# A change to a kernel

A Trainium2 kernel in raw Bass. Each change is traced through the code before it is run; then its result is given, and at the end why.

## The inputs

From the reference program:

~~~python
D_MODEL = 1024
BATCH = 1
SEQ = 1024
DEPTH = 1
DEC_BATCH = 8
DEC_SEQ = 1
PAST_LEN = 2048
PAGE_SIZE = 128
N_HEADS = 8
HEAD_DIM = 64
ATTN_WIDTH = N_HEADS * HEAD_DIM
IDX_HEADS = 4
IDX_DIM = 64
TOPK_MAX = 256
QUERY_BLOCK = 128
ROPE_THETA = 500000.0
ROPE_FRACTION = 4
CHUNK = 128
GMLP_GROUPS = 4
GMLP_WIDTH = D_MODEL // 2
N_GROUPS = 4
EXPERTS_PER_GROUP = 8
EXPERT_DIM = D_MODEL // 4
TOP_K_IN_GROUP = 2
LN_EPS = 1e-5
DEEPNORM_ALPHA = (2 * DEPTH) ** 0.25
DEEPNORM_BETA = (8 * DEPTH) ** -0.25
NEG_INF = -1e30
kernel_name = 'hybrid_dsa_gmlp_hmoe_decode_step'
~~~

The reference program's inputs, by name, type and shape:

~~~text
x_prompt: float32 [1, 1024, 1024]
x_sample: float32 [8, 1, 1024]
cache_k: float32 [160, 128, 8, 64]
cache_v: float32 [160, 128, 8, 64]
cache_kidx: float32 [160, 128, 64]
page_table: int32 [8, 16]
w_in: float32 [1024, 4932]
gate_bias: float32 [2, 1024]
ln_v_g: float32 [512]
ln_v_b: float32 [512]
w_spatial: float32 [4, 128, 128]
b_spatial: float32 [4, 128]
w_branch_a: float32 [512, 1024]
w_branch_b: float32 [512, 1024]
w_o: float32 [1024, 1024]
ln1_g: float32 [1024]
ln1_b: float32 [1024]
w_router_group: float32 [1024, 4]
b_router_group: float32 [4]
w_router_expert: float32 [4, 1024, 8]
b_router_expert: float32 [4, 8]
w_expert_gate: float32 [4, 8, 1024, 256]
w_expert_up: float32 [4, 8, 1024, 256]
w_expert_down: float32 [4, 8, 256, 1024]
ln2_g: float32 [1024]
ln2_b: float32 [1024]
~~~

## The kernel

This version passes the check below. Parts that the changes do not touch are left out, as marked.

~~~python
from contextlib import ExitStack
import numpy as np
import concourse.bass as bass
from concourse import mybir
F32 = mybir.dt.float32
BF16 = mybir.dt.bfloat16
I32 = mybir.dt.int32
U32 = mybir.dt.uint32
ALU = mybir.AluOpType
ACT = mybir.ActivationFunctionType
AX = mybir.AxisListType
P = 128
D = 1024
KC = D // P
SEQ = 1024
N_SAMPLE = 8
NT = SEQ // P
TILES = NT + 1
TOK = TILES * P
HEADS = 8
# ... lines 21 to 38 left out
ALPHA = 2.0 ** 0.25
EPS = 1e-5
class Chain:
    def __init__(self, eng, sem, start=0):
        self.eng, self.sem, self.n = eng, sem, start
    def __call__(self, ins, wait=True):
# ... lines 45 to 48 left out
def project_and_score(nc, ins, outs, keep):
    BH = N_SAMPLE * IDX_HEADS
    PAIRS = N_SAMPLE // 2
    FEW = 32
    with nc.cleanup_on_exit(), ExitStack() as ctx:
        def sb(name, shape, dt=F32):
            return ctx.enter_context(nc.sbuf_tensor(name, shape, dt))
        def sem(name):
            return nc.alloc_semaphore(name)
        ident, wi, score, score_s, x_all, early = (keep[n] for n in ("ident", "wi", "score", "score_s", "x_all", "early"))
# ... lines 59 to 76 left out
        ps = ctx.enter_context(nc.psum_tensor("ps_front", [P, 8, 512], F32))
        TURN, DOT = 2, 4
# ... lines 79 to 82 left out
        x_in = [sem(f"x_in{t}") for t in range(NT)]
# ... lines 84 to 104 left out
        summed = sem("heads_summed")
        units = [(t, p) for t in range(TOPK // P, NT) for p in range(IDX_HEADS // 2)]
# ... lines 107 to 130 left out
        def _(sp):
            def load_x(t):
                sp.dma_start(x_all[:, :, t * P:(t + 1) * P], ins["x_tiles"][t]).then_inc(x_in[t], 16)
            sp.dma_start(x_few[:], ins["x_tiles"][NT, :, :, 0:FEW]).then_inc(few_in, 16)
            for k in range(KC):
# ... lines 136 to 138 left out
                if k == KC - 2:
                    sp.dma_start(rot[:], ins["rot"]).then_inc(const_in, 16)
                    sp.dma_start(ident[:], ins["ident"]).then_inc(const_in, 16)
            load_x(1)
            sp.dma_start(cap[:], ins["causal_cap"]).then_inc(const_in, 16)
            for t in range(2, NT):
                load_x(t)
            sp.dma_start(x_all[:, :, SEQ:], ins["x_tiles"][NT, :, :, 0:N_SAMPLE]).then_inc(rest_in, 16)
# ... lines 147 to 152 left out
            for t in range(NT):
# ... lines 154 to 163 left out
                if t == NT - 2:
# ... lines 165 to 167 left out
            sp.wait_ge(acc_full, 1 + 4 * NT)
            for k in range(KC // 2, KC):
                sp.dma_start(keep["w_uv"](k), ins["w_uv"][:, k, :]).then_inc(keep["w_uv_in"][k], 16)
            for j in range(2):
                sp.wait_ge(stored[j], 48 * NT // 2)
# ... lines 173 to 176 left out
        def _(pe):
# ... lines 178 to 205 left out
            def turn_few():
                pe.wait_ge(const_in, 48)
                pe.wait_ge(roped, 1)
                for n in range(AW // P):
                    mm = nc.tensor.transpose(ps[:, TURN, n * P:(n + 1) * P], zs[:, n * P:(n + 1) * P], ident[:])
                mm.then_inc(turned_full, 1)
            def turn(t):
                pe.wait_ge(roped, t + 2)
                for c, heads in enumerate((range(2 * HEADS, ROPE_HEADS + 1, 2), range(0, HEADS, 2), range(HEADS, 2 * HEADS, 2))):
# ... lines 215 to 217 left out
                    for n, h in enumerate(heads):
                        mm = nc.tensor.transpose(ps[:, TURN + no % 2, n * P:(n + 1) * P],
                                                 z[t % 2][:, h * HD:(h + 2) * HD], ident[:])
                    mm.then_inc(turned_full, 1)
            def pick():
                pe.wait_ge(turned_read, 1)
                pe.wait_ge(acc_read, AFTER_FEW + 4)
                for h, to in ((h, to) for h in range(IDX_HEADS) for to in (0, HD)):
                    half = (h % 2) * HD
                    mm = nc.tensor.matmul(ps[to:to + HD, WI_BANK, h * N_SAMPLE:(h + 1) * N_SAMPLE], ident[:, half:half + HD],
                                          qki[:, h // 2, SEQ:SEQ + N_SAMPLE], start=True, stop=True)
                mm.then_inc(picked, 1)
            def turn_wi():
                pe.wait_ge(diag_ready, 3)
                nc.tensor.transpose(ps[0:BH, FEW_BANK, 0:N_SAMPLE], wi_rows[:].rearrange("a b h -> a (b h)"),
                                    ident[0:N_SAMPLE, 0:N_SAMPLE]).then_inc(wi_turned, 1)
# ... lines 234 to 270 left out
            for t in range(1, NT):
# ... lines 272 to 293 left out
            turn(NT - 1)
# ... lines 295 to 297 left out
        def _(act):
            def read_first():
# ... lines 300 to 306 left out
                nc.scalar.mul(wi[0:N_SAMPLE, TILES - 1, :], ps[0:N_SAMPLE, WI_BANK, 0:IDX_HEADS],
                              HD ** -0.5 * IDX_HEADS ** -0.5).then_inc(acc_read, 1)
            def read(t, g):
# ... lines 310 to 318 left out
                elif g == 2:
                    nc.scalar.copy(z[t % 2][:, 2 * AW:ROPE_HEADS * HD],
                                   ps[:, bank, 0:W_QKVI - IDX0 - IDX_HEADS]).then_inc(acc_read, 1)
                    nc.scalar.mul(wi[:, t, :], ps[:, bank, W_QKVI - IDX0 - IDX_HEADS:W_QKVI - IDX0],
# ... lines 323 to 325 left out
            def rectify(n):
                width = (units[n][0] + 1) * P
                for e in range(2):
                    u = 2 * n + e
                    act.wait_ge(dots, u + 1)
                    if n >= 1:
                        act.wait_ge(summed, u - 1)
                    banks = ps[:, DOT + 2 * e:DOT + 2 * e + 2, :].rearrange("p b c -> p (b c)")
                    nc.scalar.activation(relu[e][:, 0:width], banks[:, 0:width], ACT.Relu).then_inc(rectified, 1)
# ... lines 335 to 341 left out
            for t in range(NT):
# ... lines 343 to 362 left out
        def _(dve):
            step = Chain(dve, dve_step)
            def rotate(rows, heads, t):
# ... lines 366 to 374 left out
                step(nc.vector.tensor_tensor(x2, part[2], part[3], ALU.add))
# ... lines 376 to 397 left out
            def make_diagonals():
# ... lines 399 to 407 left out
                nc.vector.tensor_tensor(wi_rows[:], ident[0:N_SAMPLE, 0:N_SAMPLE].unsqueeze(2).to_broadcast(spread),
# ... lines 409 to 412 left out
            def sum_heads(n):
# ... lines 414 to 416 left out
                for e in range(2):
# ... lines 418 to 422 left out
                    else:
                        dve.wait_ge(summed, u)
                        last = nc.vector.scalar_tensor_tensor(s, r, weight, s, ALU.mult, ALU.add)
                    last.then_inc(summed, 1)
                if p == 1:
                    dve.wait_ge(summed, 2 * n + 2)
# ... lines 429 to 434 left out
            for t in range(1, NT):
# ... lines 436 to 448 left out
            read_turned(NT - 1)
# ... lines 450 to 471 left out
def choose_keys_and_gate(nc, ins, outs, keep, scratch):
    with nc.cleanup_on_exit(), ExitStack() as ctx:
        def sb(name, shape, dt=F32):
            return ctx.enter_context(nc.sbuf_tensor(name, shape, dt))
        def sem(name):
            return nc.alloc_semaphore(name)
        ident, score, score_s = keep["ident"], keep["score"], keep["score_s"]
# ... lines 479 to 497 left out
        N_SEARCH = NT - TOPK // P + 1
# ... lines 499 to 516 left out
        ps = ctx.enter_context(nc.psum_tensor("ps_gate", [P, 8, 512], F32))
        U, V, MIX, TURN = 0, 1, 2, 3
        FEW_BANK, FEW_SQUARES, FEW, QUARTER = 4, 5, 32, GW // 2
# ... lines 520 to 550 left out
        def _(sp):
# ... lines 552 to 560 left out
            sp.wait_ge(uv_full, 1 + NT * 2)
# ... lines 562 to 583 left out
        def _(pe):
# ... lines 585 to 609 left out
            def turn(i):
# ... lines 611 to 614 left out
                for g in range(GROUPS):
                    mm = nc.tensor.transpose(ps[:, TURN, g * P:g * P + n], u[i % 2][0:n, g * P:(g + 1) * P], ident[0:n, 0:n])
# ... lines 617 to 623 left out
            def last_mix(at, which):
# ... lines 625 to 627 left out
                if (at, which) == (1, 0):
                    turn(LAST)
                    pe.wait_ge(uv_read, 2 * NT)
# ... lines 631 to 654 left out
            for g in range(PAGES):
                nc.tensor.transpose(ps[:, MIX, g * N_SAMPLE:(g + 1) * N_SAMPLE], score_s[:, g * P:(g + 1) * P],
                                    ident[0:N_SAMPLE, 0:N_SAMPLE])
            nc.tensor.transpose(ps[0:1, MIX, 256:256 + N_SAMPLE], score_s[:, PAST:PAST + 1],
                                ident[0:N_SAMPLE, 0:N_SAMPLE]).then_inc(place_turned, 1)
# ... lines 660 to 670 left out
        def _(act):
            act.sem_inc(gates_read, 6)
            def read_few():
# ... lines 674 to 677 left out
                squares, stats, v = ps[0:N_SAMPLE, FEW_SQUARES, :], stat[0][0:N_SAMPLE, :], vb[0][0:N_SAMPLE, :]
                act.wait_ge(few_step, 4)
                nc.scalar.activation(squares, v, ACT.Copy, accum_out=stats[:, 0:1]).then_inc(few_step, 1)
                act.wait_ge(few_step, 5)
                nc.scalar.mul(stats[:, 1:2], stats[:, 0:1], -1.0 / GW).then_inc(few_step, 1)
                act.wait_ge(few_step, 6)
                nc.scalar.activation(squares, v, ACT.Square, bias=stats[:, 1:2], accum_out=stats[:, 2:3]).then_inc(few_step, 1)
                act.wait_ge(few_step, 7)
                nc.scalar.mul(stats[:, 2:3], stats[:, 2:3], 1.0 / GW).then_inc(few_step, 1)
            def read_uv(i):
# ... lines 688 to 695 left out
                nc.scalar.activation(vb[j][:], ps[:, V, :], ACT.Copy, accum_out=stat[j][:, 0:1]).then_inc(act_step, 1)
                act.wait_ge(act_step, t * 3 + 1)
                nc.scalar.mul(stat[j][:, 1:2], stat[j][:, 0:1], -1.0 / GW).then_inc(act_step, 1)
# ... lines 699 to 701 left out
                nc.scalar.activation(ps[:, V, :], ps[:, V, :], ACT.Square, bias=stat[j][:, 1:2],
                                     accum_out=stat[j][:, 2:3]).then_inc(uv_read, 1)
                act.wait_ge(uv_read, t * 2 + 2)
                nc.scalar.mul(stat[j][:, 2:3], stat[j][:, 2:3], 1.0 / GW).then_inc(act_step, 1)
            def read_mix(i):
# ... lines 707 to 712 left out
                for g in range(GROUPS):
                    c = slice(g * P, (g + 1) * P)
                    if i == 0:
                        op = nc.scalar.activation(mixb[0:N_SAMPLE, c], vb[0][0:N_SAMPLE, c], ACT.Identity,
                                                  bias=b_sp[0:N_SAMPLE, 1, g:g + 1], scale=w00[0:N_SAMPLE, g:g + 1])
                    else:
                        op = nc.scalar.activation(mixb[:, c], ps[:, MIX, c], ACT.Identity, bias=b_sp[:, 0, g:g + 1])
# ... lines 720 to 733 left out
            with act.Fori(0, KC // 2) as i:
                for j in range(2):
                    for p, (c0, n) in enumerate(PIECES):
                        at = j * 3 + p
                        act.wait_ge(made_out[at % 2], i * 96 + at // 2 * 32)
                        for which in range(3):
                            wait_alone(act, gates_full, i * 18 + at * 3 + which + 1, idle[1])
                            src, to = ps[:, SETS[at % 2][which], 0:n], made[at % 2][:, which, 0:n]
                            if which < 2:
                                op = nc.scalar.activation(to, src, ACT.Sigmoid,
                                                          bias=gate_bias[:, which, bass.ds(i * 2 + j, 1)])
# ... lines 745 to 748 left out
        def _(pool):
# ... lines 750 to 752 left out
            def normalise(i):
# ... lines 754 to 760 left out
                step(nc.gpsimd.tensor_scalar(stats[:, 3:4], stats[:, 2:3], EPS, None, ALU.add))
                step(nc.gpsimd.tensor_tensor(stats[:, 3:4], stats[:, 3:4], minus_half[0:n, :], ALU.pow))
                step(nc.gpsimd.tensor_scalar(v, v, stats[:, 1:2], stats[:, 3:4], ALU.add, ALU.mult))
                step(nc.gpsimd.tensor_tensor(v, v, ln_v[0:n, 0, :], ALU.mult))
                nc.gpsimd.tensor_tensor(v, v, ln_v[0:n, 1, :], ALU.add).then_inc(normed, 1)
# ... lines 766 to 783 left out
        def _(dve):
            step = Chain(dve, taken)
            V = nc.vector
            mine = [score[t][:] for t in range(TOPK // P, NT)] + [score_s[:]]
            def column(tile, g, dt=F32):
                return tile[0:mine[g].shape[0], g:g + 1].bitcast(dt)
            def count_all(compare):
                at = 0
                for g, s in enumerate(mine):
                    n, width = s.shape
                    at += width
                    V.tensor_scalar(waste[0:n, at - width:at], s, column(bound, g), None, compare, ALU.add,
                                    accum_out=column(number, g)).then_inc(taken, 1)
# ... lines 797 to 825 left out
            step(V.tensor_scalar(room[:], number[:], -1.0, float(TOPK), ALU.mult, ALU.add))
            for g, s in enumerate(mine):
# ... lines 828 to 830 left out
                step(V.tensor_tensor_scan(tie_no, tie, tie, 0.0, ALU.add, ALU.max))
                step(V.scalar_tensor_tensor(tie_no, tie_no, column(room, g), tie, ALU.is_le, ALU.mult))
                step(V.scalar_tensor_tensor(s, s, column(bound, g), tie_no, ALU.is_gt, ALU.add))
                if g < len(mine) - 1:
                    step(V.tensor_scalar(s, s, -1.0, -NEG, ALU.add, ALU.mult))
            own = score_s[:, PAST:PAST + 1]
            cached = score_s[:, 0:PAST]
            step(nc.vector.tensor_tensor_scan(counted, cached, cached, 0.0, ALU.add, ALU.max))
            nc.vector.scalar_tensor_tensor(cached, counted, own, cached, ALU.add, ALU.mult).then_inc(placed, 1)
# ... lines 840 to 843 left out
            step(nc.vector.tensor_scalar(ids[:, :, :, 1], ids[:, :, :, 0], 0.0, part[:], ALU.mult, ALU.add))
# ... lines 845 to 858 left out
            step(nc.vector.scalar_tensor_tensor(rows_f[:], found[:, :, 0], float(P), found[:, :, 1], ALU.mult, ALU.add))
            step(nc.vector.tensor_copy(keep["rows"][:], rows_f[:]))
def attend(nc, ins, outs, keep, scratch):
# ... lines 862 to 864 left out
    with nc.cleanup_on_exit(), ExitStack() as ctx:
        def sb(name, shape, dt=F32):
            return ctx.enter_context(nc.sbuf_tensor(name, shape, dt))
        def sem(name):
            return nc.alloc_semaphore(name)
        ident, qT, kT, v, attnT = (keep[n] for n in ("ident", "qT", "kT", "v", "attnT"))
# ... lines 871 to 878 left out
        total = [sb(f"total{j}", [P, HEADS]) for j in range(2)]
# ... lines 880 to 888 left out
        ps = ctx.enter_context(nc.psum_tensor("ps_attn", [P, 8, 512], F32))
# ... lines 890 to 908 left out
        order = list(reversed(range(NT)))
# ... lines 910 to 962 left out
        def _(pe):
# ... lines 964 to 976 left out
            def turn_probs(n, c):
                for e in range(2):
# ... lines 979 to 983 left out
                    for k in range(pieces(n, c)):
                        mm = nc.tensor.transpose(ps[:, TURN + i % 2, k * P:(k + 1) * P],
                                                 probs[n % 2][:, e, (c + k) * P:(c + k + 1) * P], ident[:])
# ... lines 987 to 1000 left out
            def spread_shares(t):
# ... lines 1002 to 1005 left out
                for hp in range(PAIRS):
                    for e in range(2):
                        h = 2 * hp + e
                        mm = nc.tensor.matmul(ps[e * HD:(e + 1) * HD, SHARE, hp * P:(hp + 1) * P],
                                              total[t % 2][:, h:h + 1].to_broadcast([P, HD]), ident[:],
                                              start=True, stop=True)
                mm.then_inc(spread, 1)
            def spread_query(b):
                if b >= 2:
                    pe.wait_ge(lg_ready, b - 1)
                for k in range(AW // P):
                    mm = nc.tensor.matmul(ps[:, 1 + 2 * (b % 2), k * P:(k + 1) * P],
                                          qT[:, k, SEQ + b:SEQ + b + 1].to_broadcast([P, P]), ident[:],
                                          start=True, stop=True)
                mm.then_inc(q_spread, 1)
            def turn_sample_logits():
                pe.wait_ge(lg_ready, N_SAMPLE)
                for half in range(2):
                    mm = nc.tensor.transpose(ps[0:n_qh, 1, half * P:(half + 1) * P], lg[:, half, :], ident[:])
                mm.then_inc(lg_turned, 1)
            def turn_sample_probs():
                pe.wait_ge(p_ready, 1)
                for half in range(2):
                    mm = nc.tensor.transpose(ps[:, 3, half * n_qh:(half + 1) * n_qh], prob_s[:, half * P:(half + 1) * P],
                                             ident[0:n_qh, 0:n_qh])
# ... lines 1031 to 1042 left out
            def turn_sample_out():
                wait_copied(pe, len(chunks) - 2)
                wait_copied(pe, len(chunks) - 1)
                for g in range(2):
                    pe.wait_ge(s_copied, g + 1)
                    for k in range(AW // P):
                        mm = nc.tensor.transpose(ps[:, TURN + g, k * P:(k + 1) * P], product[g][:, k * P:(k + 1) * P], ident[:])
# ... lines 1050 to 1081 left out
        def _(act):
            for s in range(LAST):
                if 0 <= s - 1 < N:
                    copy_chunk(act, nc.scalar.copy, "act", s - 1, 0)
                if s < N:
                    t, hp = units[s]
                    for e in range(2):
# ... lines 1089 to 1093 left out
                        nc.scalar.activation(row, row, ACT.Exp, bias=low[s % 2][:, e:e + 1], scale=-1.0,
                                             accum_out=total[t % 2][:, h:h + 1]).then_inc(exped, 1)
                if s == EXP_AT:
                    act.wait_ge(lg_ready, N_SAMPLE + 2)
                    nc.scalar.activation(prob_s[:], ps[0:n_qh, 1, 0:TOPK], ACT.Exp, bias=stat_s[:, 1:2],
                                         scale=SCALE, accum_out=stat_s[:, 2:3]).then_inc(s_exped, 1)
# ... lines 1100 to 1109 left out
        def _(dve):
            step = Chain(dve, dve_step)
            step(nc.vector.memset(own_row[:], 1 << 20))
            step(nc.vector.tensor_scalar(own_f[:], own_taken[:], -float(1 << 20), float((1 << 20) + SEQ - 1), ALU.mult, ALU.add))
            step(nc.vector.memset(probT_s[:, :, n_qh:], 0.0), wait=False)
            dve.wait_ge(own_in, 16)
            nc.vector.tensor_tensor(own_row[0:1, :], own_f[:], own_b[:], ALU.add).then_inc(own_ready, 1)
            dve.wait_ge(const_in, 16)
            def sample_logits(b):
# ... lines 1119 to 1121 left out
                for half in range(2):
                    step(nc.vector.tensor_tensor(product[half][:], k_of(b, half),
                                                 ps[:, 1 + 2 * (b % 2), :], ALU.mult))
                    last = nc.vector.tensor_reduce(lg[:, half, b * HEADS:(b + 1) * HEADS],
                                                   product[half][:].rearrange("p (h d) -> p h d", d=HD), AX.X, ALU.add)
# ... lines 1127 to 1148 left out
            for s in range(LAST):
                if s < N:
                    t, hp = units[s]
                    mask = masks[t][:] if t >= TOPK // P else first[:, t * P:t * P + (t + 1) * P]
                    for e in range(2):
                        banks = ps[:, 2 * e:2 * e + 2, :].rearrange("p b c -> p (b c)")[:, 0:(t + 1) * P]
# ... lines 1155 to 1157 left out
                        nc.vector.tensor_tensor_reduce(probs[s % 2][:, e, 0:(t + 1) * P], banks, mask, -SCALE, 3.0e38, ALU.add,
                                                       ALU.min, low[s % 2][:, e:e + 1]).then_inc(masked, 1)
                if 1 <= s <= N and units[s - 1][1] == PAIRS - 1:
                    t = units[s - 1][0]
                    dve.wait_ge(exped, 2 * s)
                    nc.vector.reciprocal(total[t % 2][:], total[t % 2][:]).then_inc(inverted, 1)
# ... lines 1164 to 1193 left out
def merge_and_route(nc, ins, outs, keep, scratch):
    with nc.cleanup_on_exit(), ExitStack() as ctx:
        def sb(name, shape, dt=F32):
            return ctx.enter_context(nc.sbuf_tensor(name, shape, dt))
        def sem(name):
            return nc.alloc_semaphore(name)
        ident, attnT, logits = keep["ident"], keep["attnT"], keep["router_logits"]
# ... lines 1201 to 1204 left out
        w_o = sb("w_o", [P, KC, D])
        w_r = sb("w_r", [P, KC, ROUTER])
        ln1 = sb("ln1", [P, 2, D])
# ... lines 1208 to 1213 left out
        hT = over[:, 0:D].rearrange("p (k n) -> p k n", k=KC)
# ... lines 1215 to 1222 left out
        marked, rest, waste = (over[:, D + n * N_EXPERTS:D + (n + 1) * N_EXPERTS] for n in range(3))
        highest = sb("highest", [P, 1])
        lgT = over[0:ROUTER, D + 3 * N_EXPERTS:D + 3 * N_EXPERTS + P]
# ... lines 1226 to 1229 left out
        ps = ctx.enter_context(nc.psum_tensor("ps_merge", [P, 8, 512], F32))
# ... lines 1231 to 1237 left out
        added = sem("added")
# ... lines 1239 to 1254 left out
        tiles = [TILES - 1] + list(range(NT))
        FEW = 32
# ... lines 1257 to 1318 left out
        def _(pe):
# ... lines 1320 to 1336 left out
            def project(i):
                t = tiles[i]
                pe.wait_ge(added, 4 + 2 * (i - 1))
# ... lines 1340 to 1344 left out
            def route(i):
                t = tiles[i]
                pe.wait_ge(h_ready, i + 1)
                for c in range(2):
                    if i >= 1:
                        pe.wait_ge(hT_read, 2 * (i - 1) + c + 1)
                    for k in range(4):
                        b = c * 4 + k
                        mm = nc.tensor.transpose(ps[:, 6 + c, k * P:(k + 1) * P], h[:, t, b * P:(b + 1) * P], ident[:])
# ... lines 1354 to 1360 left out
            def turn_logits(i):
                pe.wait_ge(lgT_read, i + 1)
                nc.tensor.transpose(ps[:, 2, P:P + ROUTER], lgT, ident[0:ROUTER, 0:ROUTER]).then_inc(lg_turned, 1)
# ... lines 1364 to 1397 left out
        def _(dve):
# ... lines 1399 to 1402 left out
            for n, (blk, p) in enumerate(units):
# ... lines 1404 to 1410 left out
                nc.vector.tensor_tensor(to, to, gates[n % 3][:, 1, 0:width], ALU.add).then_inc(merged, 1)
# ... lines 1412 to 1417 left out
            def pick(i):
# ... lines 1419 to 1424 left out
                step(V.tensor_tensor(rest.rearrange("p (g e) -> p g e", g=N_GROUPS), le.rearrange("p (g e) -> p g e", g=N_GROUPS),
                                     off_group[:].unsqueeze(2).to_broadcast([P, N_GROUPS, PER_GROUP]), ALU.add))
                first_of(rest, best1[:, col], N_EXPERTS, lambda: step(V.tensor_scalar(
                    one[:], marked, highest[:], None, ALU.is_equal)))
                step(V.scalar_tensor_tensor(rest, one[:], -3.0e30, rest, ALU.mult, ALU.add))
                first_of(rest, best2[:, col], N_EXPERTS, lambda: step(V.tensor_scalar(
                    two[:], marked, highest[:], None, ALU.is_equal)))
                step(V.tensor_tensor(both[i % 2][:], one[:], two[:], ALU.add))
                step(V.tensor_scalar(both[i % 2][:], both[i % 2][:], valid[:, col], None, ALU.mult))
                V.tensor_tensor(chosen[:, i + 1, :], chosen[:, i, :], both[i % 2][:], ALU.add).then_inc(picked, 1)
            def place(i):
                t = tiles[i]
                dve.wait_ge(ranked, i + 1)
                step(V.scalar_tensor_tensor(marked, ps[:, 3 + i % 2, 0:N_EXPERTS], float(N_EXPERTS), expert[:],
                                            ALU.mult, ALU.add))
                for which in range(2):
                    step(V.tensor_tensor(waste, choice[which][i % 2][:], marked, ALU.mult))
                    step(V.tensor_reduce(slot[:, which:which + 1], waste, AX.X, ALU.add))
                V.tensor_tensor(slot_out[:, :, t], slot[:], away[:, t:t + 1].to_broadcast([P, 2]),
                                ALU.add).then_inc(slots_ready, 1)
            dve.wait_ge(const_in, 16 * N_CONST)
            for i in range(TILES + 3):
                if i < TILES:
                    t = tiles[i]
                    hb, mean = h[:, t, :], mv[i % 2]
                    dve.wait_ge(projected, i + 1)
                    dve.wait_ge(x_in[i], 16)
                    if i == 0:
                        for late in range(2):
                            for c in range(2):
                                few = h[0:FEW, t, c * 512:(c + 1) * 512]
                                g = 2 * late + c
                                V.scalar_tensor_tensor(few, few, 1.0 if late else ALPHA, ps[g * FEW:(g + 1) * FEW, 0, :],
                                                       ALU.mult, ALU.add).then_inc(added, 1)
                            dve.wait_ge(added, 2 + 2 * late)
                    else:
                        for c in range(2):
                            cols = slice(c * 512, (c + 1) * 512)
                            V.scalar_tensor_tensor(hb[:, cols], hb[:, cols], ALPHA, ps[:, c, :],
                                                   ALU.mult, ALU.add).then_inc(added, 1)
                        dve.wait_ge(added, 4 + 2 * i)
                    for c in range(2):
                        step(V.bn_stats(stats[:, c, :], hb[:, c * 512:(c + 1) * 512]), wait=(c == 1))
                    step(V.bn_aggr(mean[:], stats[:].rearrange("p a b -> p (a b)")))
                    V.tensor_scalar(mean[:, 1:2], mean[:, 1:2], EPS, None, ALU.add).then_inc(measured, 1)
                if 1 <= i <= TILES:
                    dve.wait_ge(lg_turned, i)
                    V.tensor_tensor(logits[:, tiles[i - 1], :], ps[:, 2, P:P + ROUTER], b_r[:], ALU.add).then_inc(logits_read, 1)
                if i < TILES:
                    dve.wait_ge(powed, i + 1)
                    step(V.tensor_scalar(hb, hb, mean[:, 0:1], mean[:, 1:2], ALU.subtract, ALU.mult))
                    step(V.tensor_tensor(hb, hb, ln1[:, 0, :], ALU.mult))
                    V.tensor_tensor(hb, hb, ln1[:, 1, :], ALU.add).then_inc(h_ready, 1)
# ... lines 1478 to 1482 left out
def experts(nc, ins, outs, keep, scratch, chunk, loaded, tag):
    with nc.cleanup_on_exit(), ExitStack() as ctx:
        def sb(name, shape, dt=F32):
            return ctx.enter_context(nc.sbuf_tensor(f"{tag}_{name}", shape, dt))
        def sem(name):
            return nc.alloc_semaphore(f"{tag}_{name}")
        ident, tokens, entries, w_gu, w_dn = (keep[n] for n in ("ident", "tokens", "entries", "w_gate_up", "w_down"))
        w_in = keep["w_in"] if loaded else [sem(f"w_in{j}") for j in range(W_BUFS)]
        rows = [sb(f"e_rows{j}", [P, D]) for j in range(2)]
# ... lines 1492 to 1494 left out
        result = [sb(f"result{j}", [P, D]) for j in range(2)]
# ... lines 1496 to 1499 left out
        ps = ctx.enter_context(nc.psum_tensor(f"{tag}_ps_experts", [P, 8, 512], F32))
# ... lines 1501 to 1568 left out
        def _(pe):
# ... lines 1570 to 1578 left out
            def turn_rows(e, jw):
                j = jw % 2
                pe.wait_ge(rows_in[j], (e - j) * 8 + 16)
                for c, read in enumerate((rowsT_act, rowsT_dve)):
                    pe.wait_ge(read, e + 1)
                    for k in range(4):
                        b = c * 4 + k
                        mm = nc.tensor.transpose(ps[:, c, k * P:(k + 1) * P], rows[j][:, b * P:(b + 1) * P], ident[:])
                    mm.then_inc(rows_turned, 1)
            def turn_hidden(e, jw):
# ... lines 1589 to 1591 left out
                for k in range(F // P):
                    mm = nc.tensor.transpose(ps[:, HT, k * P:(k + 1) * P], hidden[j][:, k * P:(k + 1) * P], ident[:])
# ... lines 1594 to 1613 left out
                act.wait_ge(exp_ready, 2)
                nc.scalar.activation(e4[:], e4[:], ACT.Exp).then_inc(exped, 1)
                nc.scalar.activation(e2[:], e2[:], ACT.Exp).then_inc(exped, 1)
            act.sem_inc(rowsT_act, 1)
            act.sem_inc(hidT_read, 1)
            act.sem_inc(down_act, 2)
            def read_rows(e, jw):
                j = jw % 2
                act.wait_ge(rows_turned, e * 2 + 1)
                nc.scalar.copy(rowsT[j][:, 0:4, :], ps[:, 0, :].rearrange("p (k q) -> p k q", q=P)).then_inc(rowsT_act, 1)
            def do_silu(e, jw):
                j = jw % 2
                act.wait_ge(gate_up, e + 1)
                nc.scalar.activation(hidden[j][:], ps[:, GU, 0:F], ACT.Silu).then_inc(silu, 1)
            def read_hidden(e, jw):
                j = jw % 2
                act.wait_ge(hid_turned, e + 1)
                nc.scalar.copy(hiddenT[j][:], ps[:, HT, 0:F].rearrange("p (k q) -> p k q", q=P)).then_inc(hidT_read, 1)
            def read_down(e, jw):
                j = jw % 2
                act.wait_ge(down, e * 2 + 1)
                if not isinstance(e, int) or e >= 2:
                    act.wait_ge(stored[j], (e - j) * 8)
                nc.scalar.copy(result[j][:, 0:512], ps[:, 4 + 2 * j, :]).then_inc(down_act, 1)
            staggered(act, N_EXPERTS, [(2, read_hidden), (1, do_silu), (0, read_rows), (2, read_down)], W_BUFS)
            if loaded:
                last.scalar(act)
        @block.vector
        def _(dve):
            step = Chain(dve, list_step)
            V = nc.vector
            if loaded:
                best_g, best1, best2 = (keep["best"][:, n, :] for n in range(3))
                lg, w = keep["router_logits"][:, :, 0:N_GROUPS], keep["weights"]
                V.tensor_tensor(e4[:], lg, best_g.unsqueeze(2).to_broadcast([P, TILES, N_GROUPS]), ALU.subtract).then_inc(exp_ready, 1)
                V.tensor_tensor(e2[:], best2, best1, ALU.subtract).then_inc(exp_ready, 1)
                dve.wait_ge(counted, 1)
                step(V.tensor_reduce(most[:], counts, AX.X, ALU.max))
                step(V.tensor_copy(keep["most"][:], most[0:1, :]))
            dve.wait_ge(list_in, 16)
            step(V.tensor_scalar(wraps[:], entries[:], float(TOK), -float(TOK), ALU.is_ge, ALU.mult))
            step(V.tensor_tensor(wraps[:], wraps[:], entries[:], ALU.add))
            V.tensor_scalar(tokens[:], wraps[:], float(TOK - 1), None, ALU.min).then_inc(tokens_ready, 1)
            if loaded:
                dve.wait_ge(exped, 2)
                step(V.tensor_reduce(sum_g[:], e4[:], AX.X, ALU.add))
                step(V.tensor_scalar(den[:], e2[:], 1.0, None, ALU.add))
                step(V.tensor_tensor(den[:], den[:], sum_g[:], ALU.mult))
                step(V.reciprocal(w[:, 0, :], den[:]))
                V.tensor_tensor(w[:, 1, :], w[:, 0, :], e2[:], ALU.mult).then_inc(weighed, 1)
            dve.sem_inc(rowsT_dve, 1)
            dve.sem_inc(hid, 1)
            dve.sem_inc(down_dve, 2)
            def read_rows(e, jw):
                j = jw % 2
                dve.wait_ge(rows_turned, e * 2 + 2)
                nc.vector.tensor_copy(rowsT[j][:, 4:8, :], ps[:, 1, :].rearrange("p (k q) -> p k q", q=P)).then_inc(rowsT_dve, 1)
            def multiply(e, jw):
                j = jw % 2
                dve.wait_ge(silu, e + 1)
                nc.vector.tensor_tensor(hidden[j][:], hidden[j][:], ps[:, GU, F:2 * F], ALU.mult).then_inc(hid, 1)
            def read_down(e, jw):
                j = jw % 2
                dve.wait_ge(down, e * 2 + 2)
                if not isinstance(e, int) or e >= 2:
                    dve.wait_ge(stored[j], (e - j) * 8)
                nc.vector.tensor_copy(result[j][:, 512:D], ps[:, 5 + 2 * j, :]).then_inc(down_dve, 1)
            staggered(dve, N_EXPERTS, [(1, multiply), (0, read_rows), (2, read_down)], W_BUFS)
            if loaded:
                last.vector_spread(dve)
                last.vector(dve)
class Finish:
    def __init__(self, nc, outs, keep, scratch, sb, tag, ps, z):
        HALF = P // 2
        def sem(name):
            return nc.alloc_semaphore(f"{tag}_{name}")
        ident, weights, h, ln2, minus_half = (keep[n] for n in ("ident", "weights", "h_rows", "ln2", "minus_half2"))
        quads = [w[:].rearrange("p k n -> p (k n)").rearrange("p (r n) -> p r n", n=D) for w in keep["w_gate_up"]]
        spent = keep["attnT"][:].rearrange("p k n -> p (k n)")
        few = spent[0:N_SAMPLE, 0:2 * D].rearrange("p (w n) -> p w n", w=2)
# ... lines 1694 to 1699 stand in the diff
        var = sb("f_var", [P, TILES])
        SWAP, SWAP0 = 3, F + N_EXPERTS
        few_in = sem("f_few_in")
        pairs_in = [sem(f"f_pairs_in{t}") for t in range(NT)]
# ... lines 1704 to 1710 stand in the diff
        powed = sem("f_powed")
        gained = sem("f_gained")
        y_ready = sem("f_y")
        y_out = sem("y_out")
        dve_step = sem("f_dve_step")
        order = [NT] + list(range(NT))
        def rows_of(t):
            return P if t < NT else N_SAMPLE
        def sync(sp):
            sp.dma_start(few, scratch["pair_out"][:, SEQ:SEQ + N_SAMPLE, :].rearrange("w n d -> n w d")).then_inc(few_in, 16)
            for t in range(NT):
                rows = scratch["pair_out"][:, t * P:(t + 1) * P, :].rearrange("w (j q) d -> w q j d", j=2)
                for which in range(2):
                    sp.dma_start(quads[t // 2][which * HALF:(which + 1) * HALF, t % 2 * 2:t % 2 * 2 + 2, :],
                                 rows[which]).then_inc(pairs_in[t], 16)
            for i, t in enumerate(order):
                n = rows_of(t)
                for c in range(2):
                    cols = slice(c * 512, (c + 1) * 512)
                    sp.wait_ge(y_ready, 2 * i + c + 1)
                    sp.dma_start(outs["y_all"][t * P:t * P + n, cols], h[0:n, t, cols]).then_inc(y_out, 16)
            sp.wait_ge(y_out, 32 * TILES)
        def tensor_swap(pe):
            for which in range(2):
                mm = nc.tensor.matmul(ps[(1 - which) * HALF:(2 - which) * HALF, SWAP, SWAP0:SWAP0 + NT],
# ... lines 1736 to 1759 stand in the diff
                mine = var[0:rows_of(t), t:t + 1]
                pool.wait_ge(squared, i + 1)
                nc.gpsimd.tensor_scalar(mine, mine, 1.0 / D, EPS, ALU.mult, ALU.add).then_inc(varied, 1)
                pool.wait_ge(varied, i + 1)
                nc.gpsimd.tensor_tensor(mine, mine, minus_half[0:rows_of(t), :], ALU.pow).then_inc(powed, 1)
        V = nc.vector
        def vector_spread(dve):
# ... lines 1767 to 1772 stand in the diff
                step(V.tensor_copy(mover[own, :, j], weights[own, j, 0:NT]), wait=False)
                step(V.tensor_copy(mover[other, :, j], ps[other, SWAP, SWAP0:SWAP0 + NT]))
            V.tensor_tensor(spread, both[:].unsqueeze(1).unsqueeze(1).to_broadcast([P, NT, 2, HALF]),
                            mover[:].unsqueeze(3).to_broadcast([P, NT, 2, HALF]), ALU.mult).then_inc(spread_ready, 1)
        def vector(dve):
            step = Chain(dve, dve_step, 6)
            dve.wait_ge(keep["f_const_in"], 48)
            def last_gain(i):
                t = order[i]
                n = rows_of(t)
                dve.wait_ge(powed, i + 1)
                dve.wait_ge(gained, i + 1)
                for c in range(2):
                    cols = slice(c * 512, (c + 1) * 512)
                    V.scalar_tensor_tensor(h[0:n, t, cols], z[i % 2][0:n, cols], var[0:n, t:t + 1], ln2[0:n, 1, cols],
                                           ALU.mult, ALU.add).then_inc(y_ready, 1)
            for i, t in enumerate(order):
                n = rows_of(t)
                hb = h[0:n, t, :]
                if t == NT:
                    dve.wait_ge(few_in, 16)
# ... lines 1794 to 1808 stand in the diff
                    last_gain(i - 1)
            last_gain(len(order) - 1)
        self.sync, self.tensor_swap, self.tensor, self.scalar, self.gpsimd = sync, tensor_swap, tensor, scalar, gpsimd
        self.vector_spread, self.vector = vector_spread, vector
def finish_again(nc, outs, keep, scratch):
    with nc.cleanup_on_exit(), ExitStack() as ctx:
        def sb(name, shape, dt=F32):
            return ctx.enter_context(nc.sbuf_tensor(f"again_{name}", shape, dt))
        ps = ctx.enter_context(nc.psum_tensor("ps_again", [P, 8, 512], F32))
        last = Finish(nc, outs, keep, scratch, sb, "again", ps, [sb(f"z{j}", [P, D])[:] for j in range(2)])
        h_in = nc.alloc_semaphore("h_again_in")
        block = ctx.enter_context(nc.Block())
        @block.sync
        def _(sp):
            for t in range(TILES):
                sp.dma_start(keep["h_rows"][:, t, :], scratch["h"][t]).then_inc(h_in, 16)
            last.sync(sp)
        @block.tensor
        def _(pe):
            last.tensor_swap(pe)
            last.tensor(pe)
        @block.scalar
        def _(act):
            last.scalar(act)
        @block.gpsimd
        def _(pool):
            last.gpsimd(pool)
        @block.vector
        def _(dve):
            last.vector_spread(dve)
            dve.wait_ge(h_in, 16 * TILES)
            last.vector(dve)
def rope_table():
    rot = 2 * ROT_HALF
    inv = np.power(np.float32(500000.0), -np.arange(0, rot, 2, dtype=np.float32) / np.float32(rot)).astype(np.float32)
    pos = np.concatenate([np.arange(SEQ), np.full(P, PAST)]).astype(np.float32)
    ang = (pos[:, None] * inv[None, :]).astype(np.float32).astype(np.float64)
    t = np.stack([np.cos(ang), np.sin(ang)], 1).astype(np.float32)
    return np.ascontiguousarray(t.reshape(TILES, P, 2, ROT_HALF).transpose(1, 0, 2, 3))
def build(nc, ins, outs, scratch):
    with ExitStack() as whole:
        def sb(name, shape, dt=F32, side="left", ctx=whole):
            return ctx.enter_context(nc.sbuf_tensor(name, shape, dt, side=side))
        keep = {"ident": sb("ident", [P, P])}
        with ExitStack() as mixer:
            early = sb("early", [P, 2 * PAST], ctx=mixer)
            keep["early"], keep["v"] = early, early[:].rearrange("p (t n) -> p t n", n=AW)
            for name, shape, dt in (("wi", [P, TILES, IDX_HEADS], F32), ("own_taken", [1, N_SAMPLE], F32),
                                    ("rows", [P, 2 * N_SAMPLE], U32), ("qT", [P, AW // P, SEQ + N_SAMPLE], F32),
                                    ("kT", [P, AW // P, SEQ + N_SAMPLE], F32)):
                keep[name] = sb(name, shape, dt, ctx=mixer)
            keep["score"] = [None] * (TOPK // P) + [sb(f"score{t}", [P, (t + 1) * P], ctx=mixer)
                                                    for t in range(TOPK // P, NT)]
            keep["score_s"] = sb("score_s", [N_SAMPLE, PAST + 1], ctx=mixer)
            with nc.sbuf_tensor("x_all", [P, KC, SEQ + N_SAMPLE], F32, side="right") as keep["x_all"], \
                    nc.sbuf_tensor("front", [P, KC * W_QKVI], F32) as front:
                keep["front"] = front
                keep["w_uv_in"] = [whole.enter_context(nc.semaphore(f"w_uv_in{k}")) for k in range(KC)]
                def w_uv(k):
                    home = early if k < KC // 2 else front
                    return home[:, k % (KC // 2) * 2 * GW:(k % (KC // 2) + 1) * 2 * GW]
                keep["w_uv"] = w_uv
                project_and_score(nc, ins, outs, keep)
                choose_keys_and_gate(nc, ins, outs, keep, scratch)
            keep["attnT"] = sb("attnT", [P, AW // P, SEQ + N_SAMPLE], side="right")
            keep["w_a"] = sb("w_a", [P, AW // P, D], side="right")
            attend(nc, ins, outs, keep, scratch)
        keep["w_gate_up"] = [sb(f"w_gate_up{j}", [P, KC, 2 * F], side="right") for j in range(W_AHEAD)]
        keep["w_down"] = [sb(f"w_down{j}", [P, F // P, D], side="right") for j in range(W_AHEAD)]
        keep["w_in"] = [whole.enter_context(nc.semaphore(f"w_in_expert{j}")) for j in range(W_BUFS)]
        for name, shape, dt in (("router_logits", [P, TILES, ROUTER], F32), ("weights", [P, 2, TILES], F32),
                                ("best", [P, 3, TILES], F32), ("chosen", [P, TILES + 1, N_EXPERTS], F32), ("ones", [P, P], F32),
                                ("h_rows", [P, TILES, D], F32), ("entries", [P, N_EXPERTS], U32), ("tokens", [P, N_EXPERTS], U32), ("most", [1, 1], I32)):
            keep[name] = sb(name, shape, dt)
        merge_and_route(nc, ins, outs, keep, scratch)
        keep["ln2"] = sb("ln2", [P, 2, D])
        keep["minus_half2"] = sb("minus_half2", [P, 1])
        keep["f_const_in"] = whole.enter_context(nc.semaphore("f_const_in"))
        for j in range(W_AHEAD, W_BUFS):
            keep["w_gate_up"].append(sb(f"w_gate_up{j}", [P, KC, 2 * F]))
            keep["w_down"].append(sb(f"w_down{j}", [P, F // P, D]))
# ... lines 1890 to 1895 left out
def layout(inp):
    x = np.zeros((TOK, D), np.float32)
# ... lines 1898 to 1900 left out
    a = {"x_tiles": x.T.reshape(KC, P, TILES, P).transpose(2, 1, 0, 3),
         "w_qkvi": w_in[:, :W_QKVI].reshape(KC, P, W_QKVI),
         "rot": rope_table(), "ident": np.eye(P, dtype=np.float32),
# ... lines 1904 to 1906 left out
    o = np.cumsum([0, AW, AW, AW, IDX_HEADS * HD, HD, IDX_HEADS, GW, GW, D, D])
# ... lines 1908 to 1924 left out
    a["x_rows"] = x.reshape(TILES, P, D)
    a["w_a"] = np.asarray(inp["w_branch_a"]).reshape(AW // P, P, D).transpose(1, 0, 2)
    a["w_o"] = np.asarray(inp["w_o"]).reshape(KC, P, D).transpose(1, 0, 2)
# ... lines 1928 to 1930 left out
    for n in ("ln1_g", "ln1_b", "ln2_g", "ln2_b"):
        a[n] = np.asarray(inp[n]).reshape(1, D)
    gate, up = (np.asarray(inp[n]).reshape(N_EXPERTS, KC, P, F) for n in ("w_expert_gate", "w_expert_up"))
    a["w_gate_up"] = np.concatenate([gate, up], 3).transpose(0, 2, 1, 3)
    a["w_down"] = np.asarray(inp["w_expert_down"]).reshape(N_EXPERTS, F // P, P, D).transpose(0, 2, 1, 3)
# ... lines 1936 to 1943 left out
def kernel(**inputs):
# ... lines 1945 to 1950 left out
    shapes = {"y_all": [SEQ + N_SAMPLE, D], "k_all": [SEQ + N_SAMPLE, AW], "v_all": [SEQ + N_SAMPLE, AW],
# ... lines 1952 to 1955 left out
    shapes |= {"h": [TILES, P, D], "pair_out": [2, TOK, D]}
# ... lines 1957 to 1963 left out
    return (y[:SEQ].reshape(1, SEQ, D), y[s].reshape(N_SAMPLE, 1, D),
# ... lines 1965 to 1967 left out
~~~

## The check

Each version is built for the chip and then run in the instruction-level simulator with its race detector on. The run must end, and the outputs must be finite and agree with the reference within bounds. A version can fail by a data race, a semaphore race, a deadlock, NaN or inf, wrong values, a read of memory that it has not written, or a refusal by the build. The simulator fills memory that was never written with NaN and refuses most reads of bytes that still belong to an earlier tile.

## Change 1, to the kernel above

~~~diff
--- before.py
+++ after.py
@@ -1694,6 +1694,7 @@
         spread = spent[:, 2 * D:2 * D + NT * P].rearrange("p (t j q) -> p t j q", t=NT, j=2)
         squares = spent[:, 3 * D:4 * D]
         mover = sb("f_mover", [P, NT, 2])
+        grown = sb("f_grown", [P, P])
         both = sb("f_both", [P, HALF])
         total = sb("f_total", [P, TILES])
         centre = sb("f_centre", [P, TILES])
@@ -1704,7 +1705,9 @@
         swapped = sem("f_swapped")
         spread_ready = sem("f_spread_ready")
         summed = sem("f_summed")
-        added = sem("f_added")
+        few_added, few_centred = sem("f_few_added"), sem("f_few_centred")
+        totalled = sem("f_totalled")
+        grown_ready = sem("f_grown_ready")
         centred = sem("f_centred")
         squared = sem("f_squared")
         varied = sem("f_varied")
@@ -1736,24 +1739,41 @@
                                       ident[:, which * HALF:(which + 1) * HALF], weights[:, which ^ 1, 0:NT],
                                       start=True, stop=True)
             mm.then_inc(swapped, 1)
+        def banks(t):
+            return ps[:, 2 * (t % 4):2 * (t % 4) + 2, :].rearrange("p b c -> p (b c)")
         def tensor(pe):
+            def grow(t):
+                if t >= 4:
+                    pe.wait_ge(totalled, t - 3)
+                for c in range(2):
+                    nc.tensor.matmul(ps[:, 2 * (t % 4) + c, :], grown[:], h[:, t, c * 512:(c + 1) * 512], start=True, stop=False)
+            pe.wait_ge(grown_ready, 1)
+            grow(0)
             pe.wait_ge(spread_ready, 1)
+            grow(1)
             for t in range(NT):
                 pe.wait_ge(pairs_in[t], 32)
-                if t >= 4:
-                    pe.wait_ge(added, 1 + t - 3)
                 for c in range(2):
                     for j in range(2):
                         mm = nc.tensor.matmul(ps[j * HALF:(j + 1) * HALF, 2 * (t % 4) + c, :], spread[:, t, j, :],
-                                              quads[t // 2][:, t % 2 * 2 + j, c * 512:(c + 1) * 512], start=True, stop=True)
+                                              quads[t // 2][:, t % 2 * 2 + j, c * 512:(c + 1) * 512], start=False, stop=True)
                 mm.then_inc(summed, 1)
+                if t + 2 < NT:
+                    grow(t + 2)
         def scalar(act):
             for i, t in enumerate(order):
                 n = rows_of(t)
-                act.wait_ge(centred, i + 1)
-                if i >= 1:
+                hb = h[0:n, t, :]
+                if t == NT:
+                    act.wait_ge(few_centred, 1)
+                else:
+                    act.wait_ge(summed, t + 1)
+                    nc.scalar.activation(hb, banks(t), ACT.Copy, accum_out=total[0:n, t:t + 1]).then_inc(totalled, 1)
+                    act.wait_ge(totalled, i)
+                    nc.scalar.mul(centre[0:n, t:t + 1], total[0:n, t:t + 1], -1.0 / D).then_inc(centred, 1)
+                    act.wait_ge(centred, i)
                     act.wait_ge(squared, i)
-                nc.scalar.activation(squares[0:n, :], h[0:n, t, :], ACT.Square, bias=centre[0:n, t:t + 1],
+                nc.scalar.activation(squares[0:n, :], hb, ACT.Square, bias=centre[0:n, t:t + 1],
                                      accum_out=var[0:n, t:t + 1]).then_inc(squared, 1)
         def gpsimd(pool):
             for i, t in enumerate(order):
@@ -1767,6 +1787,7 @@
             step = Chain(dve, dve_step)
             step(V.tensor_copy(both[:], ident[:, 0:HALF]))
             step(V.tensor_tensor(both[:], both[:], ident[:, HALF:P], ALU.add))
+            V.tensor_scalar(grown[:], ident[:], ALPHA, None, ALU.mult).then_inc(grown_ready, 1)
             dve.wait_ge(swapped, 1)
             for j in range(2):
                 own, other = slice(j * HALF, (j + 1) * HALF), slice((1 - j) * HALF, (2 - j) * HALF)
@@ -1794,15 +1815,13 @@
                     step(V.tensor_scalar(few[:, 0, :], few[:, 0, :], weights[0:n, 0, t:t + 1], None, ALU.mult))
                     step(V.scalar_tensor_tensor(few[:, 0, :], few[:, 1, :], weights[0:n, 1, t:t + 1], few[:, 0, :],
                                                 ALU.mult, ALU.add))
-                    more = few[:, 0, :]
+                    V.scalar_tensor_tensor(hb, hb, ALPHA, few[:, 0, :], ALU.mult, ALU.add,
+                                           accum_out=total[0:n, t:t + 1]).then_inc(few_added, 1)
+                    dve.wait_ge(few_added, 1)
+                    V.tensor_scalar(centre[0:n, t:t + 1], total[0:n, t:t + 1], -1.0 / D, None, ALU.mult).then_inc(few_centred, 1)
+                    dve.wait_ge(few_centred, 1)
                 else:
-                    dve.wait_ge(summed, t + 1)
-                    more = ps[:, 2 * (t % 4):2 * (t % 4) + 2, :].rearrange("p b c -> p (b c)")
-                V.scalar_tensor_tensor(hb, hb, ALPHA, more, ALU.mult, ALU.add,
-                                       accum_out=total[0:n, t:t + 1]).then_inc(added, 1)
-                dve.wait_ge(added, i + 1)
-                V.tensor_scalar(centre[0:n, t:t + 1], total[0:n, t:t + 1], -1.0 / D, None, ALU.mult).then_inc(centred, 1)
-                dve.wait_ge(centred, i + 1)
+                    dve.wait_ge(centred, i)
                 V.scalar_tensor_tensor(z[i % 2][0:n, :], hb, centre[0:n, t:t + 1], ln2[0:n, 0, :],
                                        ALU.add, ALU.mult).then_inc(gained, 1)
                 if i >= 1:
~~~

### Trace

1. Hunks in order.
 - H1 adds `grown`, [128, 128] F32, 512 bytes per partition.
 - H2 replaces `added` by `few_added`, `few_centred`, `totalled` and `grown_ready`, a net three semaphores per `Finish`.
 - H3 adds `banks(t)` and `grow(t)`, which puts `grown.T @ h[:, t]` into banks 2(t%4) and 2(t%4)+1 with `start=True, stop=False`. The pair matmuls become `start=False`. ScalarE now copies PSUM to `hb` with `accum_out=total`, then makes `centre`.
 - H4 has VectorE write `grown = ALPHA * ident`.
 - H5 leaves VectorE the add only for the small tile; other tiles wait `centred, i`.

2. Space. Resident bytes in the expert stage, with four weight buffers because `quads[t // 2]` reaches 3: ident 512, attnT 16512, w_a 16384, gate/up 65536, down 32768, logits 1296, weights 72, best 108, chosen 1280, ones 512, h_rows 36864, entries and tokens 256, most 4, ln2 8192, minus_half2 4. That makes 180300. Row, rowsT, hidden, hiddenT and result pairs, with shapes inferred from their use, add 28672, giving 208972. The Trainium skill's SBUF page leaves about 208 KiB. Roughly 4,000 remain for `f_*`, `e4`, `e2`, lists and the 512 of `grown`. The small tiles visible come to under 1 KiB. Some allocations are left out, so the total is not closed, but nothing printed exceeds it.

3. Operand rules. `grown` and `h[:, t, ...]` are F32 in SBUF, K=128, M=128, N=512, one bank per matmul. The ScalarE copy reads two PSUM banks as [128, 1024] and writes SBUF in F32. The small tile's VectorE ops touch SBUF only. All are legal.

4. Does the accumulation survive? `grow(t)` with start=True clears and sets the written bits on all four quadrants of its bank. The pair matmul j=0 then adds on partitions 0–63 and j=1 on 64–127, both with start=False, so neither clears the other. Each element becomes ALPHA*h plus its pair sum. The skill's PSUM page gives this add where the bit is set. The value equals the old `hb*ALPHA + more`, up to fp32 rounding.

5. Bank reuse. `grow(4)` follows tile 2's pairs and waits `totalled >= 1`, which is tile 0's read of banks 0 and 1. `grow(5)` waits 2 for banks 2 and 3. The last, `grow(7)`, follows tile 5 and waits 4, which is tile 3's read of banks 6 and 7. All match.

6. Deadlock? PE order is grow 0, grow 1, pairs 0, grow 2, pairs 1, grow 3, pairs 2, grow 4. `grow(4)` needs ScalarE's tile 0, which needs `summed >= 1`, already issued, and the small tile's `few_centred`, which VectorE gives without PE's tile sums. At i=1 ScalarE waits totalled 1, centred 1 and squared 1; at i=8 it waits 8, 8 and 8. Tile t has i=t+1, so the `totalled` and `centred` waits are each met by its own increment, and the `squared` wait by the previous iteration's. VectorE at i=8 waits `centred, 8`; it has eight increments in all. No cycle.

7. Could `grow(0)` or `grow(1)` hit banks the experts still use? Banks 0 and 1 hold row transposes, 2 is gate/up (`ps[:, GU]`) and 3 is plausibly HT. Their reads feed the last expert's later matmuls on PE, though those PE waits are left out. VectorE's swap read of `ps[..., SWAP, SWAP0:...]` in bank 3 ends before `spread_ready`, and `grow(1)` waits for that. Banks 4 and 5 (down results) are first touched by `grow(2)`, after `pairs_in[0] >= 32`; the pair rows depend on every stored result, with the exact store wait unseen. Banks 6 and 7 come later still.

8. Who orders the accesses to `h`? PE reads h[:, t] in `grow(t)`; ScalarE overwrites it after `summed, t + 1`, raised by a later matmul. The TensorE page says matmuls complete in program order. ScalarE then waits `totalled, i` before `centred`, so VectorE sees the finished `hb` and `centre`. `last_gain` writes h after `powed`, downstream of `squared`, so the Square read is done. Tiles t and t+2 are disjoint.

9. VectorE chain. `vector` uses `Chain(dve, dve_step, 6)`; `vector_spread` makes two steps and twice two in the loop, six. The `grown` write raises `grown_ready` instead, so six still holds. Its inputs come only from `ident`.

10. `finish_again` builds another `Finish`. There `sp.dma_start(keep["h_rows"][:, t, :], scratch["h"][t]).then_inc(h_in, 16)` fills h, and only VectorE waits `dve.wait_ge(h_in, 16 * TILES)`, after `last.vector_spread(dve)`. `grown_ready` and `spread_ready` are both raised inside `vector_spread`, before that wait. So PE's `grow(0)` and `grow(1)` can read h[:, 0] and h[:, 1] while the DMA writes them. Do the pair DMAs on the same queue close it? The DMA page says completions are not ordered within a queue, and `grow(0)` does not wait for pairs at all. Formerly every reader of h stood behind VectorE. This is a real unordered read on that path.

11. Is that path run? Its call is left out. `keep["most"]`, an I32 copy of the largest expert count, and the `chunk`, `loaded` and `tag` arguments suggest a runtime branch for an expert with over 128 entries. The load is about 2*1032/32 = 64 per expert, half of one chunk, so overflow is unlikely. A detector that follows executed instructions would not meet the race if the branch is skipped.

12. Main-path h: `experts` receives `h_rows` finished by `merge_and_route`, and no DMA refills it there, so `grow(0)` reads settled bytes.

13. Weighing. The chief fault is step 10, a data race confined to `finish_again`, probably dormant for these inputs. On the main path the riskiest new access is PE's reuse of banks by `grow(t)`, closed by `pe.wait_ge(totalled, t - 3)`. The forecast is a pass, with the data race as the main alternative and space a lesser one.

Verdict before the run: it passes the check (chance of passing: 66 in 100).

### Result

The version failed with a data race.

~~~text
RaceCondition: Single-core race (core 0)
WRITE(main_e_rows0) without proper synchronization with prior op READ(main_e_rows0) which is DVE instruction #1383, but this WRITE is only synchronized with DVE instructions through #1381.
Prior Instruction I-8360 : DVE TensorScalarPtr wait:S[first_f_gained]>=1 out=[dt.float32@h_rows_set+8192:[[9216, 8], [1, 512]]] in=[dt.float32@main_e_rows0_set:[[1024, 8], [1, 512]], dt.float32@main_f_var_set+8:[[9, 8], [1, 1]], dt.float32@ln2_set+1024:[[2048, 8], [1, 512]]] op0=AluOpType.mult reverse0=False op1=AluOpType.add reverse1=False apply_transpose=False is_tensor_scalar_addr=False is_scalar_tensor_tensor=True is_tensor_tensor_scan=False negate_second_output=False  update:S[first_f_y]++1
Current Instruction I-8363 : DVE TensorScalarPtr wait:S[first_f_centred]>=2 out=[dt.float32@main_e_rows0_set:[[1024, 128], [1, 1024]]] in=[dt.float32@h_rows_set+1024:[[9216, 128], [1, 1024]], dt.float32@main_f_centre_set+1:[[9, 128], [1, 1]], dt.float32@ln2_set:[[2048, 128], [1, 1024]]] op0=AluOpType.add reverse0=False op1=AluOpType.mult reverse1=False apply_transpose=False is_tensor_scalar_addr=False is_scalar_tensor_tensor=True is_tensor_tensor_scan=False negate_second_output=False  update:S[first_f_gained]++1
~~~

## Trying a fix

The prior instruction is `last_gain(0)`, c=0: it reads `z[0]` (`main_e_rows0`) and increments `first_f_y`. The current one writes `z[0]` at i=2, waiting only `first_f_centred` >= 2, a count now raised by ScalarE. `last_gain(0)` waits for the first `gained`, likely #1381, but nothing waits for its own reads (#1383 and the c=1 half). The removed `dve.wait_ge(added, i + 1)` and VectorE `centred` wait followed them; the replacement `dve.wait_ge(centred, i)` does not. Every i >= 2 needs `last_gain(i - 2)` complete: 2*(i-1) counts of `y_ready`. Waiting there keeps ScalarE's new work. Separately, step 10's unordered PE read in `finish_again` needs PE to wait for `h_in`.

~~~diff
--- before.py
+++ after.py
@@ -1823,4 +1823,6 @@
                 else:
                     dve.wait_ge(centred, i)
+                    if i >= 2:
+                        dve.wait_ge(y_ready, 2 * (i - 1))
                 V.scalar_tensor_tensor(z[i % 2][0:n, :], hb, centre[0:n, t:t + 1], ln2[0:n, 0, :],
                                        ALU.add, ALU.mult).then_inc(gained, 1)
@@ -1846,4 +1848,5 @@
         def _(pe):
             last.tensor_swap(pe)
+            pe.wait_ge(h_in, 16 * TILES)
             last.tensor(pe)
         @block.scalar
~~~

At i=2 the wait is for 2, raised by both halves of `last_gain(0)`; at i=8 it is for 14, raised through `last_gain(6)`. All those instructions are already issued, so no deadlock arises, and both `z` buffers are covered. `h_in` reaches 144 without PE. No space is added. The remaining risk is a later hazard in bank reuse or accumulation that the first message hid, but the printed waits order those accesses. Chance of passing: 88 in 100.

The patched version passed the check.

The pass fits the wait on `y_ready`, which cures the reported pair while ScalarE keeps its new work; the patched version was not run on a chip. VectorE can no longer start a `z` write before `last_gain(i - 2)` completes. "Nothing waits for its own reads" is too wide: SP has `sp.wait_ge(y_ready, 2 * i + c + 1)`; VectorE had no such wait. "The replacement `dve.wait_ge(centred, i)` does not" is wrong about position: at `i` that wait also stands after `last_gain(i - 2)`. It covers none of those reads because ScalarE raises `centred` without waiting for them. The `h_in` hunk, untested alone, holds `grow(0)` for all nine loads.

## Why change 1 failed

The rule comes from the message: VectorE issue order does not count as synchronisation for the checker, so a completed increment that VectorE waits for, or an explicit drain, has to cover the last read of a `z` slot before its next write. The passing kernel had this from `added, i + 1` and `centred, i + 1`, raised by VectorE after `last_gain(i - 2)`. Harm on a chip is not shown here: the Trainium skill's VectorE page reports stale data for a same-engine read-after-write with no semaphore, while the reported pair is a write after a read.

The trace in hindsight. No step visited `z`. Step 8 claims to settle who orders `h` and mentions `last_gain` only as a writer of `h`, although its line also reads `z[i % 2][0:n, cols]`. Step 1 records that full tiles wait `centred, i`, but no step lists what the removed waits protected besides `hb` and `centre`. Running i=0, 1, 2 on VectorE would have shown the slot reused with no wait on `y_ready`.

Step 13 therefore names the wrong riskiest access. It also calls the race of step 10, confined to `finish_again`, the chief fault, while the reported race is in the `Finish` tagged `first`, whose `z[0]` is `main_e_rows0`.

Step 10 holds: it finds a different pair, `grow(0)` and `grow(1)` in `finish_again` against the loads of `h`. The patched version orders it with `pe.wait_ge(h_in, 16 * TILES)`. The first message does not concern that pair. Whether that path executes is not shown, so the pass may not have tested the hunk.

To carry over. When a change moves work from one engine to another, list every buffer that the removed self-waits covered, including double-buffered scratch whose own lines did not change, and look for a completion wait between the last read of a slot and its next write.
